# A change to a kernel

A Trainium2 kernel in Tile for eight cores. Each change is traced through the code before it is run; then its result is given, and at the end why.

## The inputs

From the reference program:

~~~python
D_MODEL = 1024
BATCH = 1
SEQ = 2048
DEPTH = 2
CHUNK = 64
HEAD_DIM = 64
ROPE_THETA = 10000.0
EPS = 1e-6
NEG_INF = -1e30
A_Q_HEADS = 8
A_KV_HEADS = 2
A_WINDOW = 128
A_WIN_CHUNKS = A_WINDOW // CHUNK
B_HEADS = 8
B_PREV_CHUNKS = 8
B_MAX_REL = 128
C_HEADS = 8
C_V_DIM = 2 * HEAD_DIM
Q_BLOCK = 128
A_Q = A_Q_HEADS * HEAD_DIM
A_KV = A_KV_HEADS * HEAD_DIM
A_W = A_Q
B_W = B_HEADS * HEAD_DIM
EVEN_IN = A_Q + 2 * A_KV + A_W + 4 * B_W
EVEN_MIX = A_W + B_W
C_QK = C_HEADS * 2 * HEAD_DIM
C_W = C_HEADS * C_V_DIM
ODD_IN = 2 * C_QK + 2 * C_W
N_EVEN = (DEPTH + 1) // 2
N_ODD = DEPTH // 2
EVEN_SIZES = (A_Q, A_KV, A_KV, A_W, B_W, B_W, B_W, B_W)
kernel_name = "chunk_causal_hybrid_swa_relbias_diffattn"
_drawn_inputs = setup_float32
def setup_float32(seed: int = 0) -> dict:
    key = jax.random.key(0)
    ks = jax.random.split(key, 24)
    f32 = jnp.float32
    def gain(k, shape):
        return jnp.ones(shape, f32) + 0.02 * jax.random.normal(k, shape, f32)
    return {
        "x": jax.random.normal(ks[0], (BATCH, SEQ, D_MODEL), f32),
        "ev_norm": gain(ks[1], (N_EVEN, D_MODEL)),
        "ev_w_in": jax.random.normal(ks[2], (N_EVEN, D_MODEL, EVEN_IN), f32) * D_MODEL ** -0.5,
        "ev_w_out": jax.random.normal(ks[3], (N_EVEN, EVEN_MIX, D_MODEL), f32) * EVEN_MIX ** -0.5,
        "ev_a_q_norm": gain(ks[4], (N_EVEN, HEAD_DIM)),
        "ev_a_k_norm": gain(ks[5], (N_EVEN, HEAD_DIM)),
        "ev_a_sinks": jax.random.normal(ks[6], (N_EVEN, A_Q_HEADS), f32),
        "ev_b_q_norm": gain(ks[7], (N_EVEN, HEAD_DIM)),
        "ev_b_k_norm": gain(ks[8], (N_EVEN, HEAD_DIM)),
        "ev_b_rel_bias": 0.5 * jax.random.normal(ks[9], (N_EVEN, B_HEADS, 2 * B_MAX_REL + 1), f32),
        "od_norm": gain(ks[10], (N_ODD, D_MODEL)),
        "od_w_in": jax.random.normal(ks[11], (N_ODD, D_MODEL, ODD_IN), f32) * D_MODEL ** -0.5,
        "od_w_out": jax.random.normal(ks[12], (N_ODD, C_W, D_MODEL), f32) * C_W ** -0.5,
        "od_q_norm": gain(ks[13], (N_ODD, HEAD_DIM)),
        "od_k_norm": gain(ks[14], (N_ODD, HEAD_DIM)),
        "od_lambda_q1": 0.1 * jax.random.normal(ks[15], (N_ODD, HEAD_DIM), f32),
        "od_lambda_k1": 0.1 * jax.random.normal(ks[16], (N_ODD, HEAD_DIM), f32),
        "od_lambda_q2": 0.1 * jax.random.normal(ks[17], (N_ODD, HEAD_DIM), f32),
        "od_lambda_k2": 0.1 * jax.random.normal(ks[18], (N_ODD, HEAD_DIM), f32),
        "od_subln": gain(ks[19], (N_ODD, C_V_DIM)),
    }
def setup_float32(seed=0):
    import zlib
    import numpy as np
    out = dict(_drawn_inputs(seed))
    spreads = {}
    factors = {'ev_norm': 8.0,
     'ev_a_q_norm': 8.0,
     'ev_a_k_norm': 8.0,
     'ev_a_sinks': 8.0,
     'ev_b_q_norm': 8.0,
     'ev_b_k_norm': 8.0,
     'ev_b_rel_bias': 2.875,
     'od_norm': 3.695,
     'od_q_norm': 7.012,
     'od_k_norm': 7.223,
     'od_lambda_q1': 2.692,
     'od_lambda_k1': 3.707,
     'od_lambda_q2': 2.876,
     'od_lambda_k2': 5.849,
     'od_subln': 8.0}
    for name, (base, spread) in spreads.items():
        noise = np.random.default_rng([zlib.crc32(name.encode()), seed]).standard_normal(out[name].shape)
        drawn = base * np.exp(spread * noise) if base else spread * noise
        out[name] = __import__('jax').numpy.asarray(drawn.astype(out[name].dtype))
    for name, factor in factors.items():
        out[name] = (out[name] * factor).astype(out[name].dtype)
    return out
def setup_inputs():
    return {k: jnp.asarray(v).astype(jnp.bfloat16) for k, v in setup_float32(0).items()}
~~~

## The kernel

This version passes the check below.

~~~python
import math
import numpy as np
import concourse.bass as bass
import concourse.tile as tile
from concourse import mybir
from concourse.masks import make_identity
F32 = mybir.dt.float32
F16 = mybir.dt.float16
BF16 = mybir.dt.bfloat16
ACT = mybir.ActivationFunctionType
ALU = mybir.AluOpType
AX = mybir.AxisListType
S, D, P, NT = 2048, 1024, 128, 16
EPS = 1e-6
BIG = 60000.0
GROUPS = [list(range(8))]
EVEN_OFF = dict(aq=0, ak=512, av=640, ag=768, bq=1280, bk=1792, bv=2304, bg=2816)
def input_shard_spec():
    eight = ("core_a", "core_b", "hbm")
    return {
        "ev_a_sinks": (None, eight),
        "ev_b_rel_bias": (None, eight, None),
    }
def _tables():
    inv = 1.0 / (10000.0 ** (np.arange(0, 64, 2, dtype=np.float32) / np.float32(64)))
    ang = np.arange(S, dtype=np.float32)[:, None] * inv[None, :].astype(np.float32)
    cos, sin = np.cos(ang).astype(np.float32), np.sin(ang).astype(np.float32)
    tok = lambda a: np.ascontiguousarray(a.reshape(NT, P, 32).transpose(1, 0, 2))
    ch = np.arange(S) // 64
    oh16 = (ch[None, :] % 16 == np.arange(16)[:, None]).astype(np.float32)
    oh32 = (ch[None, :] == np.arange(32)[:, None]).astype(np.float32)
    qa = np.zeros((16, S), np.float32)
    qb = np.zeros((32, S), np.float32)
    for t in range(NT):
        for cq in (2 * t, 2 * t + 1):
            cols = slice(cq * 64, cq * 64 + 64)
            okA = {(cq - j) % 16 for j in range(3)}
            okB = {(cq - j) % 16 for j in range(9)}
            for j in range(16):
                qa[j, cols] = 0.0 if j in okA else -BIG
                qb[j, cols] = 0.0 if j in okB else -BIG
            for c in range(2 * t - 8, 2 * t - 2):
                qb[16 + c % 16, cols] = 1.0
    qc = np.where(np.arange(32)[:, None] <= ch[None, :], 0.0, -BIG).astype(np.float32)
    auxA = np.stack([qa, oh16 * BIG], 1)
    auxB = np.stack([qb, np.concatenate([oh16 * BIG, oh16], 0)], 1)
    auxC = np.zeros((64, 2, S), np.float32)
    auxC[0, 1] = 1.0
    auxC[1:33] = np.stack([qc, oh32 * BIG], 1)
    return tok(cos), tok(sin), auxA.astype(np.float16), auxB.astype(np.float16), auxC.astype(np.float16)
def kernel(tc, ins, outs):
    nc = tc.nc
    out = outs[0]
    cos_np, sin_np, auxA_np, auxB_np, auxC_np = _tables()
    cos_d = nc.inline_tensor(cos_np, name="cos_tab")
    sin_d = nc.inline_tensor(sin_np, name="sin_tab")
    auxA_d = nc.inline_tensor(auxA_np, name="aux_a")
    auxB_d = nc.inline_tensor(auxB_np, name="aux_b")
    auxC_d = nc.inline_tensor(auxC_np, name="aux_c")
    lam_init = 0.8 - 0.6 * math.exp(-0.3)
    V, A, G, PE = nc.vector, nc.scalar, nc.gpsimd, nc.tensor
    pid = nc.partition_id()
    from contextlib import ExitStack
    with ExitStack() as es:
        es.enter_context(nc.allow_non_contiguous_dma(reason="small gathers"))
        es.enter_context(nc.allow_low_precision(reason="fp16 operands"))
        cst = es.enter_context(tc.tile_pool(name="cst", bufs=1))
        wk = es.enter_context(tc.tile_pool(name="wk", bufs=3))
        sm = es.enter_context(tc.tile_pool(name="sm", bufs=6))
        l1s = ExitStack()
        l1p = l1s.enter_context(tc.tile_pool(name="l1p", bufs=1))
        xo = cst.tile([P, 2, D], BF16, name="xo")
        mhalf = cst.tile([P, 4], F32, name="mhalf")
        V.memset(mhalf[:], -0.5)
        warm = cst.tile([P, 1], F32, name="warm")
        A.activation(warm[:], mhalf[:, 0:1], ACT.Exp)
        g1 = cst.tile([P, D], BF16, name="g1", tag="gd")
        nc.sync.dma_start(out=xo[:, 0, :], in_=ins["x"][0, bass.ds(pid * 128, 128), :])
        A.dma_start(out=g1[:], in_=ins["ev_norm"][0].partition_broadcast(P))
        nc.sync.dma_start(out=xo[:, 1, :], in_=ins["x"][0, bass.ds(pid * 128 + 1024, 128), :])
        def bload(ap1d, n, name, q=G):
            t = cst.tile([P, n], BF16, name=name)
            q.dma_start(out=t[:], in_=ap1d.partition_broadcast(P))
            return t
        gaq = bload(ins["ev_a_q_norm"][0], 64, "gaq")
        gak = bload(ins["ev_a_k_norm"][0], 64, "gak")
        gbq = bload(ins["ev_b_q_norm"][0], 64, "gbq")
        gbk = bload(ins["ev_b_k_norm"][0], 64, "gbk")
        gq2 = bload(ins["od_q_norm"][0], 64, "gq2")
        gk2 = bload(ins["od_k_norm"][0], 64, "gk2")
        cosT = cst.tile([P, NT, 32], F32, name="cosT", tag="yr0")
        sinT = cst.tile([P, NT, 32], F32, name="sinT", tag="yr1")
        nc.sync.dma_start(out=cosT[:], in_=cos_d[:])
        nc.sync.dma_start(out=sinT[:], in_=sin_d[:])
        w1 = cst.tile([P, 8, 512], BF16, name="w1")
        w1v = ins["ev_w_in"][0].rearrange("(k p) n -> p k n", p=P)
        kvh = (pid // 4) * 64
        hq = pid * 64
        secs = [("aq", hq), ("bq", hq), ("ak", kvh), ("bk", hq), ("av", kvh), ("bv", hq), ("ag", hq), ("bg", hq)]
        for j, (nm, off) in enumerate(secs):
            nc.sync.dma_start(out=w1[:, :, j * 64:(j + 1) * 64], in_=w1v[:, :, bass.ds(off + EVEN_OFF[nm], 64)])
        idb = cst.tile([P, P], BF16, name="idb")
        make_identity(nc, idb[:])
        idh = cst.tile([P, P], F16, name="idh")
        V.tensor_copy(idh[:], idb[:])
        QK2 = cst.tile([P, 2, 2, S], F16, name="QK2")
        hT = [cst.tile([P, 1024], F16, name=f"hT{h}") for h in range(2)]
        yT = [cst.tile([P, 8, 128], F16, name=f"yT{h}") for h in range(2)]
        x2 = cst.tile([P, 2, D], F32, name="x2")
        def rms_scale(dst, ssq, inv_n, eps, n):
            t = sm.tile([P, n], F32, name="rms_t", tag=f"rms{n}")
            V.tensor_scalar(t[:], ssq, inv_n, eps, ALU.mult, ALU.add)
            G.tensor_tensor(dst, t[:], mhalf[:, 0:n], ALU.pow)
        def a2a(src, dst):
            with tc.collective(replica_groups=GROUPS, shared_outs=[dst[:]], sems=1) as cc:
                (recv,) = cc.sems
                inc = cc.remote_dma_broadcast_einops(dst[:], src[:], remote_sem=recv, rearrange="R p S c -> S p R c")
                cc.wait_inc(recv, inc, acquire=[dst[:]])
        def gather(src, dst):
            with tc.collective(replica_groups=GROUPS, shared_outs=[dst[:]], sems=1) as cc:
                (recv,) = cc.sems
                inc = cc.remote_dma_broadcast_einops(dst[:], src[:], remote_sem=recv, repeat="R p f -> S p R f")
                cc.wait_inc(recv, inc, acquire=[dst[:]])
        ps_ = es.enter_context(tc.tile_pool(name="ps1", bufs=1, space=bass.MemoryType.PSUM))
        class PS:
            def tile(self, shape, dt, name=None, tag=None):
                tag = tag or name
                return ps_.tile(shape, dt, name=name, tag=tag, bufs={"pj": 2, "S": 2}.get(tag, 1))
        ps = PS()
        hn = {}
        def norm(src, gain, h):
            h16 = wk.tile([P, D], F16, name="h16", bufs=1)
            ss = sm.tile([P, 1], F32, name="ss2")
            A.activation(h16[:], src, ACT.Square, accum_out=ss[:])
            rs = sm.tile([P, 1], F32, name="rs2")
            rms_scale(rs[:], ss[:], 1.0 / D, EPS, 1)
            V.scalar_tensor_tensor(h16[:], src, rs[:], gain[:], ALU.mult, ALU.mult)
            hn[h] = h16
        def norm_a(src, h):
            h16 = wk.tile([P, D], F16, name="h16", bufs=1)
            ss = sm.tile([P, 1], F32, name="ss2")
            A.activation(h16[:], src, ACT.Square, accum_out=ss[:])
            rs = sm.tile([P, 1], F32, name="rs2")
            rms_scale(rs[:], ss[:], 1.0 / D, EPS, 1)
            hn[h] = (h16, rs)
        def norm_b(src, gain, h):
            h16, rs = hn[h]
            V.scalar_tensor_tensor(h16[:], src, rs[:], gain[:], ALU.mult, ALU.mult)
            hn[h] = h16
        def spread(h, dst):
            h16 = hn[h]
            th = ps.tile([P, 8, P], F16, name="thp", tag="pt")
            for k in range(8):
                PE.transpose(th[:, k, :], h16[:, k * P:(k + 1) * P], idh[:])
            A.copy(hT[h][:], th[:].rearrange("p k c -> p (k c)"))
            gather(hT[h], dst)
        hA1 = [cst.tile([P, 8, 1024], F16, name=f"hB{h}", tag=f"xh{h}") for h in range(2)]
        for h in range(2):
            norm(xo[:, h, :], g1, h)
            spread(h, hA1[h])
        QKa = l1p.tile([P, 2, S], F16, name="QKa")
        QKb = l1p.tile([P, 2, S], F16, name="QKb")
        V.memset(QKa[64:128], 0.0)
        V.memset(QKb[0:64], 0.0)
        nc.sync.dma_start(out=QKa[64:80], in_=auxA_d[:])
        nc.sync.dma_start(out=QKb[0:32], in_=auxB_d[:])
        rel = ins["ev_b_rel_bias"]
        T = nc.dram_tensor("rel_ext", [1, 384], BF16)
        r1 = rel[0, 0:1, :]
        nc.sync.dma_start(out=T[0:1, 0:256], in_=r1[:, 1:257])
        nc.sync.dma_start(out=T[0, 256:383].unsqueeze(1), in_=r1[0, 256:257].partition_broadcast(127))
        biasn = l1p.tile([P, 256], BF16, name="biasn")
        hk = wk.tile([P, 256], BF16, name="hk", tag="th", bufs=2)
        nc.sync.dma_start(out=hk[:], in_=bass.AP(T[:].tensor, 0, [[1, P], [1, 256]]))
        V.tensor_copy(biasn[:], hk[:, ::-1])
        cfb = cst.tile([P, 1], BF16, name="cfb")
        V.memset(cfb[:], 1.0)
        nc.sync.dma_start(out=cfb[16:32], in_=r1[0, 256:257].partition_broadcast(16))
        V.tensor_scalar(QKb[0:32, 0, :], QKb[0:32, 0, :], cfb[0:32], None, ALU.mult)
        sinkb = cst.tile([P, 1], BF16, name="sinkb")
        nc.sync.dma_start(out=sinkb[:], in_=ins["ev_a_sinks"][0].partition_broadcast(P))
        sink = cst.tile([P, 1], F32, name="sink")
        V.tensor_copy(sink[:], sinkb[:])
        nsk = cst.tile([P, 2], F32, name="nsk")
        V.memset(nsk[:], 3.0e38)
        V.tensor_scalar(nsk[:, 0:1], sinkb[:], -1.0, None, ALU.mult)
        def rope_tables(gq, gk, nm, pool):
            g = cst.tile([P, 2, 64], F32, name="gt" + nm)
            gn = cst.tile([P, 2, 64], F32, name="gn" + nm)
            V.tensor_scalar(g[:, 0, :], gq[:], 0.125, None, ALU.mult)
            V.tensor_copy(g[:, 1, :], gk[:])
            V.tensor_scalar(gn[:, :, 0:32], g[:, :, 32:64], -1.0, None, ALU.mult)
            V.tensor_copy(gn[:, :, 32:64], g[:, :, 0:32])
            c = pool.tile([P, NT, 2, 64], F32, name="C" + nm)
            s = pool.tile([P, NT, 2, 64], F32, name="Sn" + nm)
            for j in range(2):
                for tab, gg, dst in ((cosT, g, c), (sinT, gn, s)):
                    V.tensor_tensor(
                        dst[:, :, j, :].rearrange("p t (h d) -> p t h d", h=2),
                        tab[:].unsqueeze(2).to_broadcast([P, NT, 2, 32]),
                        gg[:, j, :].rearrange("p (h d) -> p h d", h=2).unsqueeze(1).to_broadcast([P, NT, 2, 32]),
                        ALU.mult)
            return c, s
        C1, S1 = rope_tables(gaq, gak, "1", l1p)
        gb = cst.tile([P, 2, 64], F32, name="gb")
        V.tensor_scalar(gb[:, 0, :], gbq[:], 0.125, None, ALU.mult)
        V.tensor_copy(gb[:, 1, :], gbk[:])
        w2 = cst.tile([P, 8, 512], BF16, name="w2")
        w2v = ins["od_w_in"][0].rearrange("(k p) n -> p k n", p=P)
        for j in range(4):
            nc.sync.dma_start(out=w2[:, :, j * 128:(j + 1) * 128], in_=w2v[:, :, bass.ds(pid * 128 + j * 1024, 128)])
        wo1 = cst.tile([P, 8, D], BF16, name="wo1", tag="wo")
        nc.sync.dma_start(out=wo1[0:64], in_=ins["ev_w_out"][0, 0:512, :].rearrange("(r p) n -> p r n", p=64))
        nc.sync.dma_start(out=wo1[64:128], in_=ins["ev_w_out"][0, 512:1024, :].rearrange("(r p) n -> p r n", p=64))
        g2 = cst.tile([P, D], BF16, name="g2", tag="gd")
        nc.sync.dma_start(out=g2[:], in_=ins["od_norm"][0].partition_broadcast(P))
        sub = bload(ins["od_subln"][0], 128, "sub", nc.sync)
        for m in range(2):
            nc.sync.dma_start(out=QK2[0:64, m], in_=auxC_d[:])
        subs = cst.tile([P, 128], F32, name="subs")
        V.tensor_scalar(subs[:], sub[:], 0.5 * (1.0 - lam_init), None, ALU.mult)
        lqs = [bload(ins["od_lambda_" + n][0], 64, "l" + n, nc.sync) for n in ("q1", "k1", "q2", "k2")]
        lsum = cst.tile([P, 2], F32, name="lsum")
        ltmp = cst.tile([P, 64], F32, name="ltmp")
        for j in range(2):
            V.tensor_tensor(ltmp[:], lqs[2 * j][:], lqs[2 * j + 1][:], ALU.mult)
            V.tensor_reduce(lsum[:, j:j + 1], ltmp[:], AX.X, ALU.add)
        lexp = cst.tile([P, 2], F32, name="lexp")
        A.activation(lexp[:], lsum[:], ACT.Exp)
        nlam = cst.tile([P, 1], F32, name="nlam")
        V.tensor_tensor(nlam[:], lexp[:, 1:2], lexp[:, 0:1], ALU.subtract)
        V.tensor_scalar(nlam[:], nlam[:], -lam_init, None, ALU.add)
        yr = [cst.tile([P, 8, 128], F16, name=f"yr{h}", tag=f"yr{h}") for h in range(2)]
        V1 = l1p.tile([P, NT, 128], F16, name="V1")
        V2 = cst.tile([P, NT, 130], F16, name="V2")
        V.memset(V2[:, :, 128:130], 1.0)
        SG = cst.tile([P, NT, 128], F16, name="SG")
        hA = [cst.tile([P, 8, 1024], F16, name=f"hA{h}", tag=f"xh{h}") for h in range(2)]
        def qk_norm(pj, eps):
            sq = wk.tile([P, 256], F32, name="sq", bufs=2)
            A.activation(sq[:], pj[:, 0:256], ACT.Square)
            ss = sm.tile([P, 4], F32, name="ss")
            V.tensor_reduce(ss[:], sq[:].rearrange("p (g d) -> p g d", g=4), AX.X, ALU.add)
            rs = sm.tile([P, 4], F32, name="rs")
            rms_scale(rs[:], ss[:], 1.0 / 64, eps, 4)
            qn = wk.tile([P, 4, 64], F32, name="qn", bufs=2)
            V.tensor_tensor(qn[:], pj[:, 0:256].rearrange("p (g d) -> p g d", g=4),
                            rs[:].unsqueeze(2).to_broadcast([P, 4, 64]), ALU.mult)
            return qn
        def put_qk(ps, qk16, dlo, dhi, t):
            tq = ps.tile([P, 2, P], F16, name="tq", tag="x")
            for j in range(2):
                PE.transpose(tq[:, j, :], qk16[:, j * 128:(j + 1) * 128], idh[:])
            c = slice(t * P, (t + 1) * P)
            V.tensor_copy(dlo[0:64, :, c], tq[0:64])
            A.copy(dhi[64:128, :, c], tq[64:128])
        st = {}
        rt2 = []
        dr = {}
        def live(t):
            return 0 <= t < NT
        def project1(t, ks):
            if not live(t):
                return
            if ks[0] == 0:
                st[t] = dict(pj=ps.tile([P, 512], F32, name="pj"))
            pj = st[t]["pj"]
            for k in ks:
                PE.matmul(pj[:], hA1[t // 8][:, t % 8, k * P:(k + 1) * P], w1[:, k, :], start=(k == 0), stop=(k == 7))
        def squares1(t):
            if not live(t):
                return
            d = st[t]
            d["sq"] = wk.tile([P, 256], F32, name="sq", bufs=2)
            A.activation(d["sq"][:], d["pj"][:, 0:256], ACT.Square)
        def gates1(t):
            if not live(t):
                return
            d = st[t]
            A.activation(V1[:, t, :], d["pj"][:, 256:384], ACT.Copy, scale=0.5)
            d["th"] = wk.tile([P, 128], F32, name="th", bufs=2)
            A.activation(d["th"][:], d["pj"][:, 384:512], ACT.Tanh, scale=0.5)
            ss = sm.tile([P, 4], F32, name="ss")
            V.tensor_reduce(ss[:], d["sq"][:].rearrange("p (g d) -> p g d", g=4), AX.X, ALU.add)
            d["rs"] = sm.tile([P, 4], F32, name="rs")
            rms_scale(d["rs"][:], ss[:], 1.0 / 64, EPS, 4)
        def swish1(t):
            if not live(t):
                return
            d = st[t]
            d["sg"] = wk.tile([P, 128], F32, name="sg", bufs=6)
            V.scalar_tensor_tensor(d["sg"][:], d["th"][:], 1.0, d["pj"][:, 384:512], ALU.add, ALU.mult)
        def rotate1(t):
            if not live(t):
                return
            d = st[t]
            qn = wk.tile([P, 4, 64], F32, name="qn", bufs=2)
            V.tensor_tensor(qn[:], d["pj"][:, 0:256].rearrange("p (g d) -> p g d", g=4),
                            d["rs"][:].unsqueeze(2).to_broadcast([P, 4, 64]), ALU.mult)
            qk16 = wk.tile([P, 2, 2, 64], F16, name="qk16")
            q4 = qn[:].rearrange("p (a b) d -> p a b d", a=2)
            G.tensor_tensor(qk16[:, :, 1, :], q4[:, :, 1, :], gb[:], ALU.mult)
            t1 = wk.tile([P, 2, 64], F32, name="t1", bufs=2)
            t2 = wk.tile([P, 2, 64], F32, name="t2", bufs=2)
            G.tensor_tensor(t1[:], q4[:, :, 0, :], C1[:, t], ALU.mult)
            for h in range(2):
                G.tensor_tensor(t2[:, :, h * 32:h * 32 + 32], q4[:, :, 0, 32 - h * 32:64 - h * 32],
                                S1[:, t, :, h * 32:h * 32 + 32], ALU.mult)
            G.tensor_tensor(qk16[:, :, 0, :], t1[:], t2[:], ALU.add)
            d["qk"] = qk16
        def turn1(t):
            if live(t):
                put_qk(ps, st[t]["qk"][:].rearrange("p a b d -> p (a b d)"), QKa, QKb, t)
        def geom1(t):
            n0 = max(0, t - 1)
            nn = (t + 1 - n0) * P
            f0 = max(0, t - 4)
            nf = max(0, (t - 1 - f0)) * P
            return n0, nn, f0, nf, 256 - nn, 512 - nn, 512 + nf
        def score1(t):
            if not live(t):
                return
            n0, nn, f0, nf, a0, b0, b1 = geom1(t)
            Sx = ps.tile([P, 1024], F32, name="Sx", tag="S")
            q = slice(t * P, (t + 1) * P)
            PE.matmul(Sx[:, a0:256], QKa[:, 0, q], QKa[:, 1, n0 * P:(t + 1) * P], start=True, stop=True)
            PE.matmul(Sx[:, b0:512], QKb[:, 0, q], QKb[:, 1, n0 * P:(t + 1) * P], start=True, stop=False)
            PE.matmul(Sx[:, b0:512], idb[:], biasn[:, 256 - nn:256], start=False, stop=True)
            if nf:
                PE.matmul(Sx[:, 512:b1], QKb[:, 0, q], QKb[:, 1, f0 * P:f0 * P + nf], start=True, stop=True)
            st[t]["S"] = Sx
        def peaks1(t):
            if not live(t):
                return
            n0, nn, f0, nf, a0, b0, b1 = geom1(t)
            Sx = st[t]["S"]
            nm = sm.tile([P, 2], F32, name="nm")
            V.tensor_reduce(nm[:, 0:1], Sx[:, a0:256], AX.X, ALU.max, negate=True)
            V.tensor_reduce(nm[:, 1:2], Sx[:, b0:b1], AX.X, ALU.max, negate=True)
            V.tensor_tensor(nm[:], nm[:], nsk[:], ALU.min)
            st[t]["nm"] = nm
        def exps1(t):
            if not live(t):
                return
            n0, nn, f0, nf, a0, b0, b1 = geom1(t)
            d = st[t]
            Sx, nm = d["S"], d["nm"]
            d["p"] = p = wk.tile([P, 1024], F16, name="p1", bufs=2)
            d["l"] = l = sm.tile([P, 2], F32, name="l")
            d["es"] = es = sm.tile([P, 1], F32, name="es")
            A.activation(p[:, a0:256], Sx[:, a0:256], ACT.Exp, bias=nm[:, 0:1], accum_out=l[:, 0:1])
            A.activation(p[:, b0:b1], Sx[:, b0:b1], ACT.Exp, bias=nm[:, 1:2], accum_out=l[:, 1:2])
            A.activation(es[:], sink[:], ACT.Exp, bias=nm[:, 0:1])
        def sums1(t):
            if not live(t):
                return
            d = st[t]
            V.tensor_tensor(d["l"][:, 0:1], d["l"][:, 0:1], d["es"][:], ALU.add)
            d["r"] = sm.tile([P, 2], F32, name="r")
            V.reciprocal(d["r"][:], d["l"][:])
        def flip1(t):
            if not live(t):
                return
            n0, nn, f0, nf, a0, b0, b1 = geom1(t)
            d = st[t]
            cols = [a0 + i * P for i in range(nn // P)] + [b0 + i * P for i in range(nn // P)] + [512 + i * P for i in range(nf // P)]
            d["pt"] = ps.tile([P, 8, P], F16, name="pt")
            for i, c in enumerate(cols):
                PE.transpose(d["pt"][:, i, :], d["p"][:, c:c + P], idh[:])
        def land1(t):
            if not live(t):
                return
            n0, nn, f0, nf, a0, b0, b1 = geom1(t)
            n = 2 * (nn // P) + nf // P
            d = st[t]
            d["pts"] = wk.tile([P, 8, P], F16, name="pts", bufs=2)
            A.copy(d["pts"][:, 0:n, :], d["pt"][:, 0:n, :])
        def mix1(t):
            if not live(t):
                return
            n0, nn, f0, nf, a0, b0, b1 = geom1(t)
            d = st[t]
            kts = [n0 + i for i in range(nn // P)] * 2 + [f0 + i for i in range(nf // P)]
            na, n = nn // P, len(kts)
            o = ps.tile([P, 128], F32, name="o", tag="x")
            for i in range(n):
                lo = 0 if i < na else 64
                PE.matmul(o[:, lo:lo + 64], d["pts"][:, i, :], V1[:, kts[i], lo:lo + 64],
                          start=(i == 0 or i == na), stop=(i == na - 1 or i == n - 1))
            d["y"] = y = wk.tile([P, 128], F16, name="y1")
            for j in range(2):
                c = slice(j * 64, j * 64 + 64)
                V.scalar_tensor_tensor(y[:, c], o[:, c], d["r"][:, j:j + 1], d["sg"][:, c], ALU.mult, ALU.mult)
        def tail1(t):
            if not live(t):
                return
            y = st.pop(t)["y"]
            ty = ps.tile([P, P], F16, name="ty", tag="x")
            PE.transpose(ty[:], y[:], idh[:])
            dr[t] = ty
        def drop1(t):
            if live(t):
                V.tensor_copy(yT[t // 8][:, t % 8, :], dr.pop(t)[:])
        pos = {}
        def out1(h, n, tag):
            pos[h, n] = po = ps.tile([P, 512], F32, name="po", tag=tag)
            c = slice(n * 512, (n + 1) * 512)
            for k in range(8):
                PE.matmul(po[:], yr[h][:, k, :], wo1[:, k, c], start=(k == 0), stop=(k == 7))
        def add1(h, n):
            c = slice(n * 512, (n + 1) * 512)
            V.tensor_tensor(x2[:, h, c], pos.pop((h, n))[:], xo[:, h, c], ALU.add)
        def project2(t, ks):
            if not live(t):
                return
            if ks[0] == 0:
                st[t] = dict(pj=ps.tile([P, 512], F32, name="pj", tag=("pj", "S")[t % 2]))
            pj = st[t]["pj"]
            for k in ks:
                PE.matmul(pj[:], hA[t // 8][:, t % 8, k * P:(k + 1) * P], w2[:, k, :], start=(k == 0), stop=(k == 7))
        def gates2(t):
            if not live(t):
                return
            d = st[t]
            sq = wk.tile([P, 256], F32, name="sq", bufs=2)
            A.activation(sq[:], d["pj"][:, 0:256], ACT.Square)
            A.copy(V2[:, t, 0:128], d["pj"][:, 256:384])
            th = wk.tile([P, 128], F32, name="th", bufs=2)
            A.activation(th[:], d["pj"][:, 384:512], ACT.Tanh, scale=0.5)
            ss = sm.tile([P, 4], F32, name="ss")
            V.tensor_reduce(ss[:], sq[:].rearrange("p (g d) -> p g d", g=4), AX.X, ALU.add)
            d["rs"] = sm.tile([P, 4], F32, name="rs")
            rms_scale(d["rs"][:], ss[:], 1.0 / 64, EPS, 4)
            sg = wk.tile([P, 128], F32, name="sg", bufs=6)
            V.scalar_tensor_tensor(sg[:], th[:], 1.0, d["pj"][:, 384:512], ALU.add, ALU.mult)
            V.tensor_tensor(SG[:, t, :], sg[:], subs[:], ALU.mult)
        def rotate2(t):
            if not live(t):
                return
            C2, S2 = rt2
            d = st[t]
            qn = wk.tile([P, 4, 64], F32, name="qn", bufs=2)
            V.tensor_tensor(qn[:], d["pj"][:, 0:256].rearrange("p (g d) -> p g d", g=4),
                            d["rs"][:].unsqueeze(2).to_broadcast([P, 4, 64]), ALU.mult)
            q4 = qn[:].rearrange("p (a b) d -> p a b d", a=2)
            t1 = wk.tile([P, 2, 2, 64], F32, name="u1", tag="t1", bufs=2)
            t2 = wk.tile([P, 2, 2, 64], F32, name="u2", tag="t2", bufs=2)
            bc = lambda a, n: a.unsqueeze(2).to_broadcast([P, 2, 2, n])
            for hh, E in ((0, G), (1, V)):
                E.tensor_tensor(t2[:, :, :, hh * 32:hh * 32 + 32], q4[:, :, :, 32 - hh * 32:64 - hh * 32],
                                bc(S2[:, t, :, hh * 32:hh * 32 + 32], 32), ALU.mult)
            V.tensor_tensor(t1[:], q4, bc(C2[:, t], 64), ALU.mult)
            qk16 = wk.tile([P, 256], F16, name="qk16b", tag="qk16")
            G.tensor_tensor(qk16[:], t1[:].rearrange("p a b d -> p (a b d)"), t2[:].rearrange("p a b d -> p (a b d)"), ALU.add)
            d["qk"] = qk16
        def turn2(t):
            if not live(t):
                return
            qk16 = st.pop(t)["qk"]
            tq = ps.tile([P, 2, P], F16, name="tq", tag="x")
            for j in range(2):
                PE.transpose(tq[:, j, :], qk16[:, j * 128:(j + 1) * 128], idh[:])
            c = slice(t * P, (t + 1) * P)
            for m in range(2):
                A.copy(QK2[64:128, m, :, c], tq[m * 64:m * 64 + 64])
        def step1(s):
            land1(s - 5)
            gates1(s - 1)
            project1(s, (0, 1, 2))
            drop1(s - 6)
            sums1(s - 5)
            turn1(s - 2)
            swish1(s - 1)
            if s == 15:
                add1(0, 0)
                add1(0, 1)
            exps1(s - 4)
            if s == 15:
                norm_a(x2[:, 0, :], 0)
            project1(s, (3, 4))
            score1(s - 3)
            rotate1(s - 1)
            if s == 16:
                norm_b(x2[:, 0, :], g2, 0)
                spread(0, hA[0])
            if s == 13:
                a2a(yT[0], yr[0])
            mix1(s - 5)
            peaks1(s - 3)
            project1(s, (5, 6, 7))
            squares1(s)
            flip1(s - 4)
            tail1(s - 5)
            if s == 14:
                out1(0, 0, "S")
                out1(0, 1, "pt")
        rt2.extend(rope_tables(gq2, gk2, "2", cst))
        with tc.manual_schedule(engines={mybir.EngineType.PE, mybir.EngineType.Activation, mybir.EngineType.DVE, mybir.EngineType.Pool}):
            def step2(s_):
                project2(s_, (0, 1, 2, 3, 4, 5, 6))
                turn2(s_ - 3)
                project2(s_, (7,))
                gates2(s_)
                rotate2(s_ - 1)
            LAP = 2
            for s_ in range(NT + 6):
                step1(s_)
                if s_ >= NT + 6 - LAP:
                    step2(s_ - (NT + 6 - LAP))
            a2a(yT[1], yr[1])
            for s_ in range(LAP, NT):
                step2(s_)
                if s_ == LAP:
                    out1(1, 0, "S")
                    out1(1, 1, "pt")
                    add1(1, 0)
                    add1(1, 1)
                    norm_a(x2[:, 1, :], 1)
                    norm_b(x2[:, 1, :], g2, 1)
                if s_ == LAP + 1:
                    spread(1, hA[1])
        l1s.close()
        wo2 = cst.tile([P, 8, D], BF16, name="wo2", tag="wo")
        nc.sync.dma_start(out=wo2[:], in_=ins["od_w_out"][0].rearrange("(r p) n -> p r n", p=P))
        l2p = es.enter_context(tc.tile_pool(name="l2p", bufs=1, reuse_waits="tile"))
        wc = es.enter_context(tc.tile_pool(name="wc", bufs=2, reuse_waits="tile"))
        yT2 = [l2p.tile([P, 8, 128], F16, name=f"zT{h}") for h in range(2)]
        yr2 = [l2p.tile([P, 8, 128], F16, name=f"zr{h}") for h in range(2)]
        fin = [l2p.tile([P, D], BF16, name=f"fin{h}") for h in range(2)]
        s2 = {}
        def unit_list(i):
            return [(i, k0, min(i + 1, k0 + 4)) for k0 in range(0, i + 1, 4)]
        def scores2(u):
            i, k0, k1 = u
            d = s2.setdefault(i, {})
            w = (k1 - k0) * P
            q = slice(i * P, (i + 1) * P)
            d["S"] = Sx = ps.tile([P, 2, 512], F32, name="Sa", tag="S")
            for m in range(2):
                PE.matmul(Sx[:, m, 0:w], QK2[:, m, 0, q], QK2[:, m, 1, k0 * P:k1 * P], start=True, stop=True)
        def peaks2(u):
            i, k0, k1 = u
            d = s2[i]
            w = (k1 - k0) * P
            n = i // 4 + 1
            if k0 == 0:
                d["nm16"] = sm.tile([P, 2], F16, name="nm16")
                if n > 1:
                    d["nm"] = sm.tile([P, 2, 4], F32, name="nm2")
            dst = d["nm"][:, :, k0 // 4] if n > 1 else d["nm16"][:]
            V.tensor_reduce(dst, d["S"][:, :, 0:w], AX.X, ALU.max, negate=True)
            if k1 == i + 1 and n > 1:
                V.tensor_reduce(d["nm16"][:], d["nm"][:, :, 0:n], AX.X, ALU.min)
        def row2(i):
            d = s2[i]
            for m in range(2):
                PE.matmul(d["S"][0:1, 0, m * P:(m + 1) * P], d["nm16"][:, m:m + 1], idh[:], start=True, stop=True)
        def seat2(i):
            A.copy(QK2[0:1, :, 0, i * P:(i + 1) * P], s2[i].pop("S")[0:1, 0, 0:256].rearrange("p (m c) -> p m c", m=2))
        def flip2(u, m):
            i, k0, k1 = u
            q = slice(i * P, (i + 1) * P)
            St = ps.tile([P, 4, P], F32, name="St", tag="pj")
            for k in range(k0, k1):
                PE.matmul(St[:, k - k0, :], QK2[:, m, 1, k * P:(k + 1) * P], QK2[:, m, 0, q], start=True, stop=True)
            pm = wc.tile([P, 4, P], F16, name="pm", bufs=6)
            A.activation(pm[:, 0:k1 - k0], St[:, 0:k1 - k0], ACT.Exp)
            return pm
        def mix2(u, m, pm):
            i, k0, k1 = u
            d = s2[i]
            if "o" not in d:
                d["o"] = ps.tile([P, 260], F32, name="o", tag=("x", "pt")[rank[i] % 2])
            for k in range(k0, k1):
                PE.matmul(d["o"][:, m * 130:m * 130 + 129], pm[:, k - k0, :], V2[:, k, 0:129],
                          start=(k == 0 and m == 0), stop=(k == i and m == 1))
        def blend2(i):
            d = s2[i]
            o = d["o"]
            w = sm.tile([P, 4], F32, name="w2s")
            A.activation(w[:, 0:1], o[:, 128:129], ACT.Copy, scale=nlam[:])
            A.copy(w[:, 1:2], o[:, 258:259])
            A.activation(w[:, 2:3], o[:, 128:129], ACT.Copy, scale=math.sqrt(EPS))
            t2 = wc.tile([P, 128], F32, name="t2b", bufs=2)
            A.activation(t2[:], o[:, 130:258], ACT.Copy, scale=w[:, 0:1])
            A.activation(w[:, 3:4], w[:, 2:3], ACT.Square, scale=w[:, 1:2])
            d["w"], d["t2"] = w, t2
        def join2(i):
            d = s2[i]
            d["oc"] = oc = wc.tile([P, 128], F32, name="oc", bufs=3)
            V.scalar_tensor_tensor(oc[:], d["o"][:, 0:128], d["w"][:, 1:2], d["t2"][:], ALU.mult, ALU.add)
            d["ep"] = d["w"][:, 3:4]
        def scale2(i):
            d = s2[i]
            jk = wc.tile([P, 128], F32, name="jk", bufs=1)
            ss = sm.tile([P, 1], F32, name="sso")
            A.activation(jk[:], d["oc"][:], ACT.Square, accum_out=ss[:])
            d["og"] = og = wc.tile([P, 128], F32, name="og", bufs=2)
            G.tensor_tensor(og[:], d["oc"][:], SG[:, i, :], ALU.mult)
            t = sm.tile([P, 1], F32, name="rst")
            G.tensor_scalar(t[:], ss[:], 1.0 / 128, d["ep"], ALU.mult, ALU.add)
            rs = sm.tile([P, 1], F32, name="rso")
            G.tensor_tensor(rs[:], t[:], mhalf[:, 0:1], ALU.pow)
            d["f"] = rs
        def shape2(i):
            d = s2[i]
            d["y"] = y = wc.tile([P, 128], F16, name="y2", bufs=6)
            G.tensor_scalar(y[:], d["og"][:], d["f"][:], None, ALU.mult)
        def tail2(grp):
            ty = ps.tile([P, 4, P], F16, name="ty2", tag="S")
            for n, i in enumerate(grp):
                PE.transpose(ty[:, n, :], s2.pop(i)["y"][:], idh[:])
            s2["ty", grp] = ty
        def drop2(grp):
            i = grp[0]
            A.copy(yT2[i // 8][:, i % 8:i % 8 + len(grp), :], s2.pop(("ty", grp))[:, 0:len(grp)])
        fa = [cst.tile([P, 2, 8, 512], BF16, name=f"fa{h}", tag=f"xh{h}") for h in range(2)]
        po2 = {}
        def out2(h, n, ks):
            c = slice(n * 512, (n + 1) * 512)
            if ks[0] == 0:
                po2[h, n] = ps.tile([P, 512], F32, name="po2", tag="S")
            po = po2[h, n]
            for k in ks:
                PE.matmul(po[:], yr2[h][:, k, :], wo2[:, k, c], start=(k == 0), stop=(k == 7))
            if ks[-1] == 7:
                V.tensor_tensor(fin[h][:, c], po[:], x2[:, h, c], ALU.add)
        def deliver(h, n):
            c = slice(n * 512, (n + 1) * 512)
            gather(fin[h][:, c], fa[h][:, n])
            ov = out[0, h * 1024:(h + 1) * 1024, c].rearrange("(r p) d -> p r d", p=P)
            nc.sync.dma_start(out=ov, in_=fa[h][:, n])
        order = list(range(8)) + list(range(15, 7, -1))
        rank = {i: n for n, i in enumerate(order)}
        clans = [(0, 1, 2, 3), (4, 5, 6, 7), (12, 13, 14, 15), (9, 10, 11), (8,)]
        units = [u for i in order for u in unit_list(i)]
        NU = len(units)
        AHEAD = 6
        plan = {}
        def at_tick(j, kind, f, *a):
            plan.setdefault((j, kind), []).append((f, a))
        def fire(j, kind):
            for f, a in plan.pop((j, kind), []):
                f(*a)
        LO, HI = (0, 1, 2, 3), (4, 5, 6, 7)
        def arrive(j, grp):
            drop2(grp)
            if 7 in grp:
                a2a(yT2[0], yr2[0])
                for n in range(2):
                    at_tick(j + 4 + 3 * n, "pe", out2, 0, n, LO)
                    at_tick(j + 5 + 3 * n, "pe", out2, 0, n, HI)
                    at_tick(j + 6 + 3 * n, "pe", deliver, 0, n)
            if grp == clans[-1]:
                a2a(yT2[1], yr2[1])
                for n in range(2):
                    out2(1, n, LO + HI)
                    deliver(1, n)
        def ask(a, j):
            if a < NU:
                u = units[a]
                scores2(u)
                peaks2(u)
                if u[2] == u[0] + 1:
                    at_tick(j + 2, "mid", row2, u[0])
                    at_tick(j + 2, "mid", seat2, u[0])
        with tc.manual_schedule(engines={mybir.EngineType.PE, mybir.EngineType.Activation, mybir.EngineType.DVE, mybir.EngineType.Pool}):
            step2(NT)
            for a in range(AHEAD):
                fire(a - AHEAD, "mid")
                ask(a, a - AHEAD)
                if a in (1, 3):
                    step2(NT + (a + 1) // 2)
            j, held = 0, None
            while j < NU or held or plan:
                now = []
                for m in range(2):
                    if j < NU:
                        now.append(flip2(units[j], m))
                    if held:
                        mix2(held[0], m, held[1][m])
                    if m == 0:
                        fire(j, "mid")
                fire(j, "pe")
                fire(j, "act")
                ask(j + AHEAD, j)
                fire(j, "dve")
                if held and held[0][2] == held[0][0] + 1:
                    i = held[0][0]
                    at_tick(j + 1, "act", blend2, i)
                    at_tick(j + 1, "dve", join2, i)
                    at_tick(j + 2, "act", scale2, i)
                    at_tick(j + 2, "dve", shape2, i)
                    for grp in clans:
                        if i == max(grp, key=lambda t: rank[t]):
                            at_tick(j + 4, "pe", tail2, grp)
                            at_tick(j + 4, "act", arrive, j + 4, grp)
                held = (units[j], now) if j < NU else None
                j += 1
~~~

## The check

Each version is built for the chip and then run in the instruction-level simulator with its race detector on. The run must end, and the outputs must be finite and agree with the reference within bounds. A version can fail by a data race, a semaphore race, a deadlock, NaN or inf, wrong values, a read of memory that it has not written, or a refusal by the build. The simulator fills memory that was never written with NaN and refuses most reads of bytes that still belong to an earlier tile. Tile gives a tile its slot at its first write; tiles of one tag take their slots in the order in which the code first writes them, while other ready work may be reordered; a deadlock over slots is found when the kernel is built. The race detector takes semaphore waits and drains, with what follows from them, as order. Queue order serves between TensorE's matmuls and transposes, except in the row-tile case below; on another engine it does not order a compute instruction's write after an earlier compute instruction's read, whatever the distance. It also counts as data races, when nothing orders them, two engines on one PSUM bank and 32-partition quadrant, reads included; two matmuls from different row tiles of one tiling mode into one bank and quadrant; and two Pool instructions in which different Q7 cores both read or both write the same 16 partitions, the cores being counted from each operand's start partition. A wait on an engine's compute instruction covers its earlier compute instructions. Most reads of SBUF or PSUM bytes last written under another tensor's name are refused, padding included.

## Change 1, to the kernel above

~~~diff
--- before.py
+++ after.py
@@ -136,20 +136,27 @@
             rms_scale(rs[:], ss[:], 1.0 / D, EPS, 1)
             V.scalar_tensor_tensor(h16[:], src, rs[:], gain[:], ALU.mult, ALU.mult)
             hn[h] = h16
-        def norm_a(src, h):
-            h16 = wk.tile([P, D], F16, name="h16", bufs=1)
-            ss = sm.tile([P, 1], F32, name="ss2")
-            A.activation(h16[:], src, ACT.Square, accum_out=ss[:])
+        nsq = {}
+        def power(h, n):
+            if n == 0:
+                nsq[h] = (wk.tile([P, D], F16, name="h16", bufs=1), sm.tile([P, 2], F32, name="ss4"))
+            h16, ss = nsq[h]
+            c = slice(n * 512, (n + 1) * 512)
+            A.activation(h16[:, c], x2[:, h, c], ACT.Square, accum_out=ss[:, n:n + 1])
+        def norm_a(h):
+            h16, ss = nsq[h]
+            st_ = sm.tile([P, 1], F32, name="ss2")
+            V.tensor_tensor(st_[:], ss[:, 0:1], ss[:, 1:2], ALU.add)
             rs = sm.tile([P, 1], F32, name="rs2")
-            rms_scale(rs[:], ss[:], 1.0 / D, EPS, 1)
+            rms_scale(rs[:], st_[:], 1.0 / D, EPS, 1)
             hn[h] = (h16, rs)
         def norm_b(src, gain, h):
             h16, rs = hn[h]
             V.scalar_tensor_tensor(h16[:], src, rs[:], gain[:], ALU.mult, ALU.mult)
             hn[h] = h16
-        def spread(h, dst):
+        def spread(h, dst, tag="pt"):
             h16 = hn[h]
-            th = ps.tile([P, 8, P], F16, name="thp", tag="pt")
+            th = ps.tile([P, 8, P], F16, name="thp", tag=tag)
             for k in range(8):
                 PE.transpose(th[:, k, :], h16[:, k * P:(k + 1) * P], idh[:])
             A.copy(hT[h][:], th[:].rearrange("p k c -> p (k c)"))
@@ -414,7 +421,7 @@
             if not live(t):
                 return
             if ks[0] == 0:
-                st[t] = dict(pj=ps.tile([P, 512], F32, name="pj", tag=("pj", "S")[t % 2]))
+                st[t] = dict(pj=ps.tile([P, 512], F32, name="pj", tag=("pj", "pj", "pt")[t % 3] if t < 8 else "S"))
             pj = st[t]["pj"]
             for k in ks:
                 PE.matmul(pj[:], hA[t // 8][:, t % 8, k * P:(k + 1) * P], w2[:, k, :], start=(k == 0), stop=(k == 7))
@@ -435,7 +442,7 @@
             V.scalar_tensor_tensor(sg[:], th[:], 1.0, d["pj"][:, 384:512], ALU.add, ALU.mult)
             V.tensor_tensor(SG[:, t, :], sg[:], subs[:], ALU.mult)
         def rotate2(t):
-            if not live(t):
+            if t not in st or "qk" in st[t]:
                 return
             C2, S2 = rt2
             d = st[t]
@@ -454,71 +461,65 @@
             G.tensor_tensor(qk16[:], t1[:].rearrange("p a b d -> p (a b d)"), t2[:].rearrange("p a b d -> p (a b d)"), ALU.add)
             d["qk"] = qk16
         def turn2(t):
-            if not live(t):
+            if t not in st or "qk" not in st[t]:
                 return
             qk16 = st.pop(t)["qk"]
-            tq = ps.tile([P, 2, P], F16, name="tq", tag="x")
+            tq = ps.tile([P, 2, P], F16, name="tq", tag="x" if t < 8 else "pj")
             for j in range(2):
                 PE.transpose(tq[:, j, :], qk16[:, j * 128:(j + 1) * 128], idh[:])
             c = slice(t * P, (t + 1) * P)
             for m in range(2):
                 A.copy(QK2[64:128, m, :, c], tq[m * 64:m * 64 + 64])
+        def regain(h, tags):
+            for n in range(2):
+                out1(h, n, tags[n])
+                add1(h, n)
+                power(h, n)
+            norm_a(h)
         def step1(s):
             land1(s - 5)
             gates1(s - 1)
             project1(s, (0, 1, 2))
             drop1(s - 6)
+            if s == 13:
+                a2a(yT[0], yr[0])
             sums1(s - 5)
             turn1(s - 2)
             swish1(s - 1)
-            if s == 15:
-                add1(0, 0)
-                add1(0, 1)
             exps1(s - 4)
             if s == 15:
-                norm_a(x2[:, 0, :], 0)
+                norm_b(x2[:, 0, :], g2, 0)
             project1(s, (3, 4))
             score1(s - 3)
             rotate1(s - 1)
-            if s == 16:
-                norm_b(x2[:, 0, :], g2, 0)
-                spread(0, hA[0])
-            if s == 13:
-                a2a(yT[0], yr[0])
             mix1(s - 5)
             peaks1(s - 3)
+            if s == 15:
+                spread(0, hA[0])
             project1(s, (5, 6, 7))
             squares1(s)
             flip1(s - 4)
             tail1(s - 5)
             if s == 14:
-                out1(0, 0, "S")
-                out1(0, 1, "pt")
+                regain(0, ("S", "pt"))
         rt2.extend(rope_tables(gq2, gk2, "2", cst))
-        with tc.manual_schedule(engines={mybir.EngineType.PE, mybir.EngineType.Activation, mybir.EngineType.DVE, mybir.EngineType.Pool}):
-            def step2(s_):
-                project2(s_, (0, 1, 2, 3, 4, 5, 6))
-                turn2(s_ - 3)
-                project2(s_, (7,))
-                gates2(s_)
-                rotate2(s_ - 1)
-            LAP = 2
-            for s_ in range(NT + 6):
-                step1(s_)
-                if s_ >= NT + 6 - LAP:
-                    step2(s_ - (NT + 6 - LAP))
-            a2a(yT[1], yr[1])
-            for s_ in range(LAP, NT):
-                step2(s_)
-                if s_ == LAP:
-                    out1(1, 0, "S")
-                    out1(1, 1, "pt")
-                    add1(1, 0)
-                    add1(1, 1)
-                    norm_a(x2[:, 1, :], 1)
-                    norm_b(x2[:, 1, :], g2, 1)
-                if s_ == LAP + 1:
-                    spread(1, hA[1])
+        def step2(s_):
+            project2(s_, (0, 1, 2, 3, 4, 5, 6))
+            turn2(s_ - 3)
+            project2(s_, (7,))
+            gates2(s_)
+            rotate2(s_ - 1)
+        es.enter_context(tc.manual_schedule(engines={mybir.EngineType.PE, mybir.EngineType.Activation, mybir.EngineType.DVE, mybir.EngineType.Pool}))
+        for s_ in range(NT + 5):
+            step1(s_)
+            if s_ == NT + 3:
+                project2(0, tuple(range(8)))
+        drop1(NT - 1)
+        a2a(yT[1], yr[1])
+        gates2(0)
+        step2(1)
+        step2(2)
+        regain(1, ("S", "S"))
         l1s.close()
         wo2 = cst.tile([P, 8, D], BF16, name="wo2", tag="wo")
         nc.sync.dma_start(out=wo2[:], in_=ins["od_w_out"][0].rearrange("(r p) n -> p r n", p=P))
@@ -607,7 +608,7 @@
             d["y"] = y = wc.tile([P, 128], F16, name="y2", bufs=6)
             G.tensor_scalar(y[:], d["og"][:], d["f"][:], None, ALU.mult)
         def tail2(grp):
-            ty = ps.tile([P, 4, P], F16, name="ty2", tag="S")
+            ty = ps.tile([P, 4, P], F16, name="ty2", tag="pj")
             for n, i in enumerate(grp):
                 PE.transpose(ty[:, n, :], s2.pop(i)["y"][:], idh[:])
             s2["ty", grp] = ty
@@ -630,9 +631,9 @@
             gather(fin[h][:, c], fa[h][:, n])
             ov = out[0, h * 1024:(h + 1) * 1024, c].rearrange("(r p) d -> p r d", p=P)
             nc.sync.dma_start(out=ov, in_=fa[h][:, n])
-        order = list(range(8)) + list(range(15, 7, -1))
+        order = list(range(NT))
         rank = {i: n for n, i in enumerate(order)}
-        clans = [(0, 1, 2, 3), (4, 5, 6, 7), (12, 13, 14, 15), (9, 10, 11), (8,)]
+        clans = [(0, 1, 2, 3), (4, 5, 6, 7), (8, 9, 10, 11), (12, 13, 14), (15,)]
         units = [u for i in order for u in unit_list(i)]
         NU = len(units)
         AHEAD = 6
@@ -664,36 +665,67 @@
                 if u[2] == u[0] + 1:
                     at_tick(j + 2, "mid", row2, u[0])
                     at_tick(j + 2, "mid", seat2, u[0])
-        with tc.manual_schedule(engines={mybir.EngineType.PE, mybir.EngineType.Activation, mybir.EngineType.DVE, mybir.EngineType.Pool}):
-            step2(NT)
-            for a in range(AHEAD):
-                fire(a - AHEAD, "mid")
-                ask(a, a - AHEAD)
-                if a in (1, 3):
-                    step2(NT + (a + 1) // 2)
-            j, held = 0, None
-            while j < NU or held or plan:
-                now = []
-                for m in range(2):
-                    if j < NU:
-                        now.append(flip2(units[j], m))
-                    if held:
-                        mix2(held[0], m, held[1][m])
-                    if m == 0:
-                        fire(j, "mid")
-                fire(j, "pe")
-                fire(j, "act")
-                ask(j + AHEAD, j)
-                fire(j, "dve")
-                if held and held[0][2] == held[0][0] + 1:
-                    i = held[0][0]
-                    at_tick(j + 1, "act", blend2, i)
-                    at_tick(j + 1, "dve", join2, i)
-                    at_tick(j + 2, "act", scale2, i)
-                    at_tick(j + 2, "dve", shape2, i)
-                    for grp in clans:
-                        if i == max(grp, key=lambda t: rank[t]):
-                            at_tick(j + 4, "pe", tail2, grp)
-                            at_tick(j + 4, "act", arrive, j + 4, grp)
-                held = (units[j], now) if j < NU else None
-                j += 1
+        step2(3)
+        norm_b(x2[:, 1, :], g2, 1)
+        step2(4)
+        spread(1, hA[1], "S")
+        NA = 12
+        asked = 0
+        def ask_next(j, n=1):
+            nonlocal asked
+            for _ in range(n):
+                ask(asked, j)
+                asked += 1
+        tick = -30
+        for s_ in range(5, 8):
+            step2(s_)
+            fire(tick, "mid")
+            ask_next(tick, 1)
+            tick += 1
+        for s_ in range(8, 11):
+            turn2(s_ - 3)
+            if s_ == 8:
+                rotate2(7)
+            for _ in range(3):
+                fire(tick, "mid")
+                ask_next(tick, 1)
+                tick += 1
+        for _ in range(2):
+            fire(tick, "mid")
+            tick += 1
+        assert asked == NA
+        sown = {3: (8,), 4: (9,), 5: (10,), 6: (11,), 7: (12, 13), 8: (14, 15)}
+        j, held = 0, None
+        while j < NU or held or plan:
+            now = []
+            fire(j, "join")
+            for m in range(2):
+                if j < NU:
+                    now.append(flip2(units[j], m))
+                if held:
+                    mix2(held[0], m, held[1][m])
+                if m == 0:
+                    fire(j, "mid")
+            fire(j, "pe")
+            fire(j, "act")
+            for s_ in sown.get(j, ()):
+                step2(s_)
+            if 9 <= j <= 11:
+                rotate2(NT - 1)
+                turn2(j + 4)
+                ask_next(j, 3)
+            elif j > 11:
+                ask_next(j)
+            fire(j, "dve")
+            if held and held[0][2] == held[0][0] + 1:
+                i = held[0][0]
+                at_tick(j + 1, "join", blend2, i)
+                at_tick(j + 1, "join", join2, i)
+                at_tick(j + 2, "act", scale2, i)
+                at_tick(j + 2, "dve", shape2, i)
+                for grp in clans:
+                    if i == max(grp, key=lambda t: rank[t]):
+                        at_tick(j + 4, "pe", tail2, grp)
+                        at_tick(j + 4, "act", arrive, j + 4, grp)
+            held = (units[j], now) if j < NU else None
+            j += 1
~~~

### Trace

1. Hunks, in order.
 - `norm_a` is split into `power(h, n)` (ACT, half columns, tiles h16 with bufs=1 and ss4) and `norm_a(h)` (DVE add, then `rms_scale`). `spread` gains a tag.
 - `project2` changes tags: pj, pj, pt for t < 8, S after. `rotate2` and `turn2` guard on `st`; the `tq` tag is x, or pj from t = 8.
 - `regain(h, tags)` is new: `out1`, `add1`, `power` for n = 0, 1, then `norm_a`. It is called at the end of `step1(14)` with ("S", "pt"), and after `step2(2)` with ("S", "S").
 - `step1`: `a2a(yT[0], yr[0])` moves up behind `drop1`; `norm_b` and `spread` for half 0 move to s = 15.
 - The manual schedule is entered on `es`; there are 21 steps, with `drop1(NT - 1)` after them.
 - `tail2` uses tag pj; `order` and `clans` become ascending.
 - The last part: NA = 12 units asked early, `sown` steps, `blend2` and `join2` under kind "join".

2. PSUM space. Tags: pj 2 slots of one bank, S 2 slots of two banks (`Sx` is [P, 1024] F32, 4 KiB), pt one bank, x one bank: 2 + 4 + 1 + 1 = 8 banks. `thp` [P, 8, 128] F16 is 2 KiB and fits S or pt. No new tag is added, and the space closes at eight banks.

3. `power` operands. `x2[:, h, c]` is SBUF F32 written by `add1`; the Square accumulates into `ss[:, n:n+1]`, both columns written before `V.tensor_tensor(st_[:], ss[:, 0:1], ss[:, 1:2], ALU.add)`. The h16 halves together cover 1024 columns, and `norm_b` overwrites h16 wholly. Legal and fully written, so values are the same sum of squares.

4. `a2a` at s = 13. `drop1(13 - 6)` writes `yT[0][:, 7, :]` immediately before it, so all eight blocks are written. `yr[0]` is first read by `out1(0, ...)` at s = 14. That closes on the `drop1` line.

5. Slots at s = 14, first half of `regain`. S holds `Sx` of t = 10 and t = 11: `score1(11)` runs at s = 14, and `exps1(10)` ran earlier in the same step. `out1(0, 0, "S")` therefore needs the slot of t = 10, whose readers `peaks1(10)` (s = 13) and `exps1(10)` (s = 14) precede it in code. It proceeds, then `add1(0, 0)` on DVE and `power(0, 0)` on ACT.

6. Second half: `out1(0, 1, "pt")`. Who owns pt then? The order inside `step1(14)` is `flip1(s - 4)`, `tail1(s - 5)`, then `regain`. `flip1(10)` has just written `d["pt"] = ps.tile([P, 8, P], F16, name="pt")`. The tag pt has one slot by `{"pj": 2, "S": 2}.get(tag, 1)`. The reader of that tile is `A.copy(d["pts"][:, 0:n, :], d["pt"][:, 0:n, :])` in `land1(10)`, called as `land1(s - 5)` at s = 15. So the matmuls of `out1(0, 1)` wait for an ACT instruction written after `regain`.

7. Is that wait itself fatal? In the version before the change the same `out1(0, 1, "pt")` stood at the end of s = 14, and nothing on ACT between there and `land1(10)` used its result: `add1(0, 1)` came at s = 15 behind `swish1`, and `norm_a` behind `exps1`. PE could stand still until `land1(10)` finished. So the wait alone closes; what matters is what now lies between on ACT.

8. After the change, `regain` puts on ACT, before `step1(15)` begins, `A.activation(h16[:, c], x2[:, h, c], ACT.Square, accum_out=ss[:, n:n + 1])` with n = 1. It reads `x2[:, 0, 512:1024]`, written by `add1(0, 1)` on DVE, which reads `po` of (0, 1), which PE can write only once pt is released. The chain is:
 - ACT `power(0, 1)` waits on DVE `add1(0, 1)`;
 - DVE `add1(0, 1)` waits on PE `out1(0, 1)`;
 - PE `out1(0, 1)` waits on the release of pt, that is ACT `land1(10)`;
 - ACT `land1(10)` stands behind `power(0, 1)` in the ACT stream.
 The PSUM page of the Trainium skill says the ScalarE queue is strict FIFO, so `land1(10)` cannot overtake.

9. Can the scheduler move `land1(10)` ahead? `es.enter_context(tc.manual_schedule(engines={...Activation...}))` is entered before the loop and names ACT, PE, DVE and Pool, so these streams are taken in code order. The body of `manual_schedule` is not printed; its name, and the hand-interleaved steps that rest on it, show that order. On that reading the cycle closes, and slot allocation finds no releasable pt at build.

10. Could pt be free another way? `flip1(10)` is live (t = 10), with nn = 256 and nf = 384: seven transposes written, all before `regain`. There is no second slot, and the slot goes out at first write, so `flip1(10)` owns it. The suspicion stands.

11. `regain(1, ("S", "S"))`. `exps1(15)` ran at s = 19, so both S slots are free; `out1(1, 0)` and `out1(1, 1)` each get one. No cycle here. `project2(2)` takes pt: `flip1(15)` at s = 19, `land1(15)` at s = 20, ahead of `step2(2)`. Free.

12. `project2` with pj, pj, pt: t = 3 needs the slot of t = 0, last read in `rotate2(0)`, issued in `step2(1)`. t = 5 (pt) needs t = 2, last read in `rotate2(2)` in `step2(3)`. For t = 8 on, S: `step2(15)` takes a slot while `rotate2(14)` follows in that same step, with two slots available. These close.

13. Early asks. The units of i = 0..3 number four, those of i = 4..7 eight: 12 = NA. `turn2(7)` runs at s_ = 10 before units 6b, 7a, 7b are asked. At j = 9, 10, 11 three asks each: unit 8c holds its S slot until `seat2` at "mid" of j = 11, and 9a, 9b and 9c pass through the other slot, 9c keeping it until j = 12; at j = 11 the "mid" firing precedes 10a. With slots taken from a free pool this proceeds. `turn2(12)` runs in `step2(15)` at j = 8 and `turn2(13..15)` at j = 9..11, before unit 13 is asked.

14. Weighing. The ranking fault is the cycle of steps 6 to 9: ACT's second `power` at s = 14 sits ahead of `land1(10)`, which alone frees the single pt slot its own input needs. It arises on every run of the code order, at build, before any value or race could be judged. The forecast is a deadlock; the remaining doubt is only whether the unprinted manual schedule keeps ACT in code order.

Verdict before the run: it deadlocks (chance of passing: 8 in 100).

### Result

The version deadlocked.

~~~text
concourse.bass_interp.DeadlockException: Deadlock detected!
Tile wo2_1716 (needed by I-1717, InstDMACopy from kernel.py::525) is waiting for a slot of tag 'wo' of pool 'cst' (bufs=1); all of that tag's slots are held by wo1_253.
Tile po_1273 (needed by I-1274, InstMatmult from kernel.py::416) is waiting for a slot of tag 'pt' of pool 'ps1' (bufs=1); all of that tag's slots are held by pt_1250.
If the tiles on a line above must be live at the same time, raise bufs= for their tag or give some of them another tag.
Core 0, ins I-1275, InstMatmult from kernel.py::416 deadlocked waiting for instruction I-1274, InstMatmult from kernel.py::416 to start in instruction I-1275
Core 0, ins I-1276, InstMatmult from kernel.py::416 deadlocked waiting for instruction I-1275, InstMatmult from kernel.py::416 to start in instruction I-1276
Core 0, ins I-1282, InstTensorTensor from kernel.py::419 deadlocked waiting for instruction I-1281, InstMatmult from kernel.py::416 to complete in instruction I-1282
Core 0, ins I-1283, InstActivation from kernel.py::145 deadlocked waiting for instruction I-1282, InstTensorTensor from kernel.py::419 to complete in instruction I-1283
Core 0, ins I-1285, InstTensorTensor from kernel.py::149 deadlocked waiting for instruction I-1283, InstActiv
~~~

## Trying a fix

Steps 6 to 9 found it: `po_1273` is (0, 1), `pt_1250` is `flip1(10)`'s tile, I-1282 is `add1`, I-1283 `power`; `wo2_1716` merely waits behind. S supplies a releasable slot. A like cycle at tick 23, among unit 31, `po2` and unit 32, needs `out2` later.

~~~diff
--- before.py
+++ after.py
@@ -502,5 +502,5 @@
             tail1(s - 5)
             if s == 14:
-                regain(0, ("S", "pt"))
+                regain(0, ("S", "S"))
         rt2.extend(rope_tables(gq2, gk2, "2", cst))
         def step2(s_):
@@ -650,7 +650,7 @@
                 a2a(yT2[0], yr2[0])
                 for n in range(2):
-                    at_tick(j + 4 + 3 * n, "pe", out2, 0, n, LO)
-                    at_tick(j + 5 + 3 * n, "pe", out2, 0, n, HI)
-                    at_tick(j + 6 + 3 * n, "pe", deliver, 0, n)
+                    at_tick(j + 4 + 4 * n, "pe", out2, 0, n, LO)
+                    at_tick(j + 5 + 4 * n, "pe", out2, 0, n, HI)
+                    at_tick(j + 6 + 4 * n, "pe", deliver, 0, n)
             if grp == clans[-1]:
                 a2a(yT2[1], yr2[1])
~~~

`add1(0, 0)` frees an S slot before `out1(0, 1)`, while t = 11 keeps the other; bank totals stay eight. Later, unit 31 is asked at tick 22 and keeps S until mid 24. The old `out2` at 23 would leave unit 32 no slot; starting at 24 leaves one. `arrive` at 16 makes both starts 20 and 24. The remaining risk is another hidden slot or pool fault in the rewritten schedule. Chance of passing: 72 in 100.

The patched version passed the check.

The run confirms that the two edits together pass the check; the patched version was not run on a chip. It cures the first fault and keeps the early `power`. It gives up an overlap: the matmuls of `out1(0, 1)` now wait for `add1(0, 0)`. The second half of `regain` could instead follow `land1(10)` at s = 15. The cycle at tick 23 is read from the code; no run tested the 4 * n spacing alone.

## Why change 1 failed

The deciding rule is that a tile of a tag whose slots are all held waits for a release, and that release must not depend, through data or through the code order of an engine's stream where a manual schedule fixes it, on anything that waits for that tile. Here it stood behind the tile's own consumer chain on ACT. The slot rule is in the message; code order on ACT follows from the engines that `manual_schedule` lists and from this result. Before change 1, `add1` and `norm_a` came at s = 15, after `land1(10)`.

On a chip. The build stops while the instructions are being ordered, so no program exists and nothing reaches a chip.

The trace in hindsight. Steps 6 to 8 decided it, and the message confirms their chain as far as it is printed. Step 9 left open whether the unprinted manual schedule keeps ACT in code order; the result bears out that it does.

Step 13 counts the asks up to j = 11 rightly, but stops there. It leaves unchecked the later ticks, where `out2` shares tag S with units asked nine ahead. The passing run of the patched version, in which `regain(0, ("S", "S"))` takes S twice while t = 11 still holds a slot, fits the free pool that step 13 assumed.

To carry over. When a consumer on one engine is moved ahead of that engine's next step under a manual schedule, check whether its input waits for a tile slot whose last reader stands later on the same engine, or anywhere else behind an instruction that waits for that slot. When the distance of early asks changes, recount the slots at every later tick that shares their tag.
